# Hybrid layer: gated linear attention, spatial gating unit, output projection, residual

A Trainium2 kernel in Tile, and a series of changes to it. Each change is traced through the code, then its result is given.

The kernel normalises and transposes `x` into `hTh` and `hTl`, runs gated linear attention over four heads in 128-token blocks, then a spatial gating unit, and finally an output projection with a post-norm and the residual. The matmuls of `proj_tok`, `proj_col`, `attend`, `product_h` and `product` use operands that `split` divides into a high and a low F32R part, and `mm3` adds three of their products in a PSUM bank of the eight-slot `ps` tag. The gating and output products use block sums of a seven-product scheme; the sums of `w_out` are formed early, one unit of `units` at a time through the one-slot tiles `wb` and `wh`, and parked in the DRAM tile `wo_d` for `right`. Heads are software-pipelined: `later` queues closures such as `products`, `attend` and `out`, and `tick`, called twice per projection, traces them between matmuls. Dependencies between accesses of the same tile, and the release of a slot after its last accessor, order the engines and the DMA queues.

## The inputs

The reference program's inputs, by name, type and shape:

~~~text
x: float32 [1, 1024, 1024]
pre_norm_g: float32 [1, 1024]
w_in: float32 [1, 1024, 6160]
w_a2: float32 [1, 16, 512]
b_a2: float32 [1, 512]
a_ln_g: float32 [1, 1024]
a_ln_b: float32 [1, 1024]
a_w_s: float32 [1, 8, 128, 128]
a_b_s: float32 [1, 8, 128]
b_norm_g: float32 [1, 1024]
w_out: float32 [1, 2048, 1024]
post_norm_g: float32 [1, 1024]
~~~

## The kernel

This version passes the check below.

~~~python
from contextlib import ExitStack
import concourse.bass as bass
import concourse.tile as tile
from concourse import mybir
from concourse.masks import make_identity
from concourse._compat import with_exitstack
F32 = mybir.dt.float32
F32R = mybir.dt.float32r
U8 = mybir.dt.uint8
AF = mybir.ActivationFunctionType
ALU = mybir.AluOpType
PSUM = bass.MemoryType.PSUM
P = 128
S = 1024
D = 1024
NT = S // P
KT = D // P
H = 4
DK = 128
DV = 256
G = 8
CH = 64
TAU = 16.0
EPS = 1e-6
C_U, C_V, C_G = 0, 1024, 2048
C_Q, C_K, C_BV, C_BG, C_LR = 3072, 3584, 4096, 5120, 6144
RANK = 16
@with_exitstack
def hybrid_layer(
    ctx: ExitStack,
    tc: tile.TileContext,
    x: bass.AP,
    pre_g: bass.AP,
    w_in: bass.AP,
    w_a2: bass.AP,
    b_a2: bass.AP,
    ln_g: bass.AP,
    ln_b: bass.AP,
    w_s: bass.AP,
    b_s: bass.AP,
    bn_g: bass.AP,
    w_out: bass.AP,
    post_g: bass.AP,
    out: bass.AP,
):
    nc = tc.nc
    x, out = x[0], out[0]
    pre_g, w_in, w_a2, b_a2 = pre_g[0], w_in[0], w_a2[0], b_a2[0]
    ln_g, ln_b, w_s, b_s = ln_g[0], ln_b[0], w_s[0], b_s[0]
    bn_g, w_out, post_g = bn_g[0], w_out[0], post_g[0]
    def row_bc(v, n):
        return v.rearrange("(o n) -> o n", o=1).to_broadcast([P, n])
    const = ctx.enter_context(tc.tile_pool(name="const", bufs=1))
    wts = ctx.enter_context(tc.tile_pool(name="wts", bufs=1))
    dram = ctx.enter_context(tc.tile_pool(name="dram", bufs=1, space=bass.MemoryType.DRAM))
    hps = ctx.enter_context(ExitStack())
    hp = hps.enter_context(tc.tile_pool(name="hp", bufs=1, side="right", reuse_waits="tile"))
    mixs = ctx.enter_context(ExitStack())
    mixp = mixs.enter_context(tc.tile_pool(name="mixp", bufs=1))
    psum = ctx.enter_context(tc.tile_pool(name="psum", bufs=8, space=PSUM))
    def bank():
        return psum.tile([P, 512], F32, tag="ps", name="ps")
    pending = []
    def later(fn, n=1):
        pending.append([n, fn])
    def tick():
        due = []
        for p in list(pending):
            p[0] -= 1
            if p[0] <= 0:
                pending.remove(p)
                due.append(p[1])
        for fn in due:
            fn()
    ident = const.tile([P, P], F32, name="ident")
    make_identity(nc, ident)
    LINE = 32
    neghalf = const.tile([P, LINE], F32, name="neghalf")
    nc.vector.memset(neghalf, -0.5)
    def rsqrt(dst, mean, more=None):
        if more is None:
            nc.gpsimd.tensor_scalar(out=dst, in0=mean, scalar1=EPS, scalar2=None, op0=ALU.add)
        else:
            nc.gpsimd.tensor_scalar(
                out=dst, in0=mean, scalar1=EPS, scalar2=more, op0=ALU.add, op1=ALU.add
            )
        nc.gpsimd.tensor_tensor(out=dst, in0=dst, in1=neghalf[:, : dst.shape[-1]], op=ALU.pow)
    def split(hi, lo, src, eng=None):
        nc.scalar.copy(out=hi, in_=src)
        return (eng or nc.vector).tensor_tensor(out=lo, in0=src, in1=hi.bitcast(F32), op=ALU.subtract)
    def mm3(ps, a, b, start, stop, goes_on=False):
        how = {"skip_group_check": True} if goes_on else {}
        nc.tensor.matmul(ps, a[0], b[0], start=start, stop=False, **how)
        nc.tensor.matmul(ps, a[0], b[1], start=False, stop=False, **how)
        nc.tensor.matmul(ps, a[1], b[0], start=False, stop=stop, **how)
    W = 512
    def granule(shape):
        g = wts.tile([P, 2] + shape, F32R, tag="gr", name="gr", bufs=4)
        return g[:, 0], g[:, 1]
    def raw_tile(shape):
        return wts.tile([P] + shape, F32, tag="raw", name="raw", bufs=3)
    def block_a(cols, before=lambda k2: None, fine=False, early=0):
        got = []
        for k2 in range(KT // 2):
            before(k2)
            raw = raw_tile([2, W])
            c = 0
            for c0, n in cols:
                (nc.scalar if k2 < early else nc.sync).dma_start(
                    raw[:, :, c : c + n],
                    w_in[k2 * 256 : (k2 + 1) * 256, c0 : c0 + n].rearrange("(k p) c -> p k c", p=P),
                )
                c += n
            hi, lo = granule([2, W])
            if fine:
                for j in range(2):
                    split(hi[:, j], lo[:, j], raw[:, j])
            else:
                split(hi, lo, raw)
            got += [(hi[:, j], lo[:, j]) for j in range(2)]
        return got
    def block_b(cols):
        got = []
        for k4 in range(KT // 4):
            raw = raw_tile([4, 256])
            for i, c0 in enumerate(cols):
                nc.sync.dma_start(
                    raw[:, :, i * P : (i + 1) * P],
                    w_in[k4 * 512 : (k4 + 1) * 512, c0 : c0 + P].rearrange("(k p) c -> p k c", p=P),
                )
            hi, lo = granule([4, 256])
            split(hi, lo, raw)
            got += [(hi[:, j], lo[:, j]) for j in range(4)]
        return got
    hTh, hTl = (
        [hp.tile([P, 4, S], F32R, tag="q", name="hT", bufs=4) for _ in range(2)] for _ in range(2)
    )
    hp.tile([P, 56], F32, name="pad")
    def hT(k, cols):
        return hTh[k // 4][:, k % 4, cols], hTl[k // 4][:, k % 4, cols]
    def proj_tok(ts, blk):
        ps = [bank() for _ in ts]
        for k, w in enumerate(blk):
            for p, t in zip(ps, ts):
                mm3(p, hT(k, slice(t * P, (t + 1) * P)), w, k == 0, k == KT - 1)
            if k % 4 == 3:
                tick()
        return ps
    def proj_col(hf, blk, i):
        ps = bank()
        for k, (wh, wl) in enumerate(blk):
            c = slice(i * P, (i + 1) * P)
            mm3(ps, (wh[:, c], wl[:, c]), hT(k, slice(hf * 512, (hf + 1) * 512)), k == 0, k == KT - 1)
            if k % 4 == 3:
                tick()
        return ps
    def slot_b(shape, dt=F32):
        return mixp.tile(shape, dt, tag="mixB", name="mixB", bufs=3)
    v0, sg0 = slot_b([P, NT, DV]), slot_b([P, NT, DV])
    lr_raw = const.tile([P, KT, RANK], F32, name="lr_raw")
    def evac_gate(sg, src, bg):
        nc.scalar.activation(out=sg, in_=src, func=AF.Silu)
        nc.gpsimd.tensor_tensor(out=sg, in0=sg, in1=bg, op=ALU.mult)
    def first_block(ts):
        for t, p in zip(ts, proj_tok(ts, blk)):
            nc.scalar.copy(out=v0[:, t], in_=p[:, 0:DV])
            evac_gate(sg0[:, t], p[:, DV:], bg0)
    wo_d = dram.tile([8, 4, P, 2 * W], F32, name="wo_d")
    def wout_sums(j, half):
        b = mixp.tile([P, 4, 256], F32, tag="wb", name="wb")
        hi = mixp.tile([P, 4, 256], F32R, tag="wh", name="wh")
        for i, (row, col) in enumerate(((8, 0), (8, 1), (0, 0), (0, 1))):
            c = col * W + half * 256
            nc.sync.dma_start(b[:, i], w_out[(row + j) * P : (row + j + 1) * P, c : c + 256])
        def sums():
            sub = lambda out, a, c: nc.vector.tensor_tensor(out=out, in0=a, in1=c, op=ALU.subtract)
            sub(b[:, 0], b[:, 1], b[:, 0])
            sub(b[:, 1], b[:, 3], b[:, 1])
            sub(b[:, 3], b[:, 3], b[:, 0])
            sub(b[:, 2], b[:, 2], b[:, 3])
            split(hi, b.bitcast(F32R), b)
            for part, c in ((hi.bitcast(F32), half * 256), (b, W + half * 256)):
                nc.sync.dma_start(wo_d[j, :, :, c : c + 256].rearrange("i p c -> p i c"), part)
        return sums
    units = [(j, half) for j in range(8) for half in range(2)]
    def next_unit(after):
        if units:
            sums = wout_sums(*units.pop(0))
            with tc.issue_after(after.ins):
                sums()
    with tc.tile_pool(name="pre", bufs=2) as pre:
        xts = {}
        def load(t, n=1):
            xts[t] = pre.tile([P, D], F32, tag="xt", name="xt", bufs=3)
            for i in range(n):
                c = slice(i * D // n, (i + 1) * D // n)
                nc.sync.dma_start(xts[t][:, c], x[t * P : (t + 1) * P, c])
        def prep(t):
            xt = xts.pop(t)
            h = pre.tile([P, D], F32, tag="h", name="h", bufs=2)
            ss = pre.tile([P, LINE], F32, tag="ss", name="ss", bufs=3)
            halves = [slice(j * W, (j + 1) * W) for j in range(2)]
            if t == 0:
                for j, c in enumerate(halves):
                    nc.scalar.activation(
                        out=h[:, c], in_=xt[:, c], func=AF.Square, scale=D ** -0.5, accum_out=ss[:, j : j + 1]
                    )
            else:
                nc.scalar.activation(out=h, in_=xt, func=AF.Square, scale=D ** -0.5, accum_out=ss[:, 0:1])
            rstd = ss[:, 0:1]
            rsqrt(rstd, rstd, ss[:, 1:2] if t == 0 else None)
            for j, c in enumerate(halves):
                nc.vector.scalar_tensor_tensor(
                    out=h[:, c], in0=xt[:, c], scalar=rstd, in1=gain[:, c], op0=ALU.mult, op1=ALU.mult
                )
                pt = bank()
                for k in range(4):
                    kk = 4 * j + k
                    nc.tensor.transpose(pt[:, k * P : (k + 1) * P], h[:, kk * P : (kk + 1) * P], ident)
                ts = slice(t * P, (t + 1) * P)
                last = split(hTh[j][:, :, ts], hTl[j][:, :, ts], pt.rearrange("p (k c) -> p k c", k=4))
            return last
        load(0, 2)
        gain = pre.tile([P, D], F32, name="gain", bufs=1)
        nc.sync.dma_start(gain, row_bc(pre_g, D))
        prep(0)
        blk = block_a(
            ((C_BV, DV), (C_BG, DV)), lambda k2: load(1) if k2 == 2 else None, fine=True, early=2
        )
        load(2)
        bg0 = const.tile([P, DV], F32, tag="bg", name="bg0")
        nc.gpsimd.dma_start(bg0, row_bc(bn_g[0:DV], DV))
        nc.sync.dma_start(
            lr_raw, w_in[:, C_LR : C_LR + RANK].rearrange("(k p) c -> p k c", p=P)
        )
        for t in range(NT - 2):
            first_block((t,))
            if t + 3 < NT:
                load(t + 3)
            if t == 0:
                prep(1)
            last = prep(t + 2)
            if t >= 1:
                next_unit(last)
    mix_d = dram.tile([2 * H, P, S], F32, name="mix_d")
    with tc.tile_pool(name="gla", bufs=1) as gp:
        causal = gp.tile([P, P], F32, tag="ks", name="causal")
        nc.gpsimd.memset(causal, 1.0)
        nc.gpsimd.affine_select(
            out=causal, in_=causal, pattern=[[1, P]], base=0, channel_multiplier=-1,
            compare_op=ALU.is_ge, fill=0.0,
        )
        causal_m = gp.tile([P, 4, P], U8, name="causal_m")
        for j in range(4):
            nc.vector.tensor_copy(causal_m[:, j], causal)
        seg = gp.tile([P, 512], F32, name="seg")
        nc.vector.memset(seg, 1.0)
        nc.vector.memset(seg.rearrange("p (n c) -> p n c", c=CH)[:, :, 0:1], 0.0)
        w2_raw = gp.tile([P, 512], F32, tag="ks", name="w2_raw")
        nc.gpsimd.memset(w2_raw, 0.0)
        for i in range(4):
            nc.gpsimd.dma_start(w2_raw[32 * i : 32 * i + RANK], w_a2)
        w2 = gp.tile([P, H * DK], F32R, name="w2")
        nc.scalar.copy(out=w2, in_=w2_raw)
        nc.vector.tensor_tensor(
            out=w2[32:64], in0=w2_raw[32:64], in1=w2[32:64].bitcast(F32), op=ALU.subtract
        )
        ba = gp.tile([P, LINE], F32, name="ba")[:, 0:H]
        nc.gpsimd.dma_start(ba, b_a2.rearrange("(h p) -> p h", p=P))
        scm = gp.tile([P, 4, P], F32, name="scm")
        nc.gpsimd.memset(scm, 0.0)
        w_lr = [gp.tile([P, 4, P], F32R, tag="sc" + i, name="w_lr", bufs=2) for i in "hl"]
        for r, w in enumerate(w_lr):
            nc.gpsimd.memset(w.bitcast(F32), 0.0)
            src = lr_raw[:, 4 * r : 4 * r + 4]
            for i in (0, 1, 3):
                nc.scalar.copy(out=w[:, :, 32 * i : 32 * i + RANK], in_=src)
            nc.gpsimd.tensor_tensor(
                out=w[:, :, 64 : 64 + RANK], in0=src, in1=w[:, :, 0:RANK].bitcast(F32), op=ALU.subtract
            )
        lrT = gp.tile([P, S], F32R, name="lrT")
        for hf in range(2):
            first_block((NT - 2 + hf,))
            pl = bank()
            c = slice(hf * 512, (hf + 1) * 512)
            for k in range(KT):
                for i, part in enumerate(hT(k, c)):
                    nc.tensor.matmul(
                        pl, w_lr[k // 4][:, k % 4], part,
                        start=(k == 0 and i == 0), stop=(k == KT - 1 and i == 1),
                    )
            nc.scalar.copy(out=lrT[:, c], in_=pl)
            nc.vector.tensor_tensor(
                out=lrT[96:128, c], in0=pl[96:128], in1=lrT[96:128, c].bitcast(F32), op=ALU.subtract
            )
        tt = nc.vector.tensor_tensor
        stt = nc.vector.scalar_tensor_tensor
        sc_q = DK ** -0.5
        def gates(hd, hf):
            pz = bank()
            nc.tensor.matmul(
                pz, w2[:, hd * DK : (hd + 1) * DK], lrT[:, hf * 512 : (hf + 1) * 512],
                start=True, stop=True,
            )
            bias = ba[:, hd : hd + 1]
            f = gp.tile([P, 8, CH], F32, tag="f", name="f")
            sp = f.rearrange("p n c -> p (n c)")
            nc.scalar.activation(out=sp, in_=pz, func=AF.Abs, bias=bias)
            m = gp.tile([P, 8, CH], F32, tag="m", name="m")
            mf = m.rearrange("p n c -> p (n c)")
            nc.vector.tensor_scalar(
                out=mf, in0=pz, scalar1=bias, scalar2=0.0, op0=ALU.add, op1=ALU.min
            )
            nc.scalar.activation(out=sp, in_=sp, func=AF.Exp, scale=-1.0)
            nc.scalar.activation(out=sp, in_=sp, func=AF.Ln, bias=1.0)
            tt(out=mf, in0=mf, in1=sp, op=ALU.subtract)
            b = gp.tile([P, 8, CH], F32, tag="b", name="b")
            nc.vector.tensor_tensor_scan(
                out=b.rearrange("p n c -> p (n c)"), data0=seg, data1=mf, initial=0.0,
                op0=ALU.mult, op1=ALU.add,
            )
            d = gp.tile([P, 8, CH], F32, tag="d", name="d")
            tt(
                out=d, in0=b, in1=b[:, :, CH // 2 - 1 : CH // 2].to_broadcast([P, 8, CH]),
                op=ALU.subtract,
            )
            nc.gpsimd.tensor_tensor(
                out=f, in0=b[:, :, CH - 1 : CH].to_broadcast([P, 8, CH]), in1=b, op=ALU.subtract
            )
            ke = gp.tile([P, 8, CH], F32, tag="ke", name="ke")
            nc.scalar.activation(out=ke, in_=d, func=AF.Exp, scale=-1.0 / TAU)
            nc.scalar.activation(out=d, in_=d, func=AF.Exp, scale=1.0 / TAU)
            nc.scalar.activation(out=b, in_=b, func=AF.Exp, scale=1.0 / TAU)
            nc.scalar.activation(out=f, in_=f, func=AF.Exp, scale=1.0 / TAU)
            dec = gp.tile([P, LINE, 1], F32, tag="dec", name="dec", bufs=2)[:, 0:8]
            nc.vector.tensor_copy(dec, b[:, :, CH - 1 : CH])
            dec2 = gp.tile([P, LINE, 1], F32, tag="dec2", name="dec2", bufs=3)[:, 0:4]
            tt(out=dec2, in0=dec[:, 0::2], in1=dec[:, 1::2], op=ALU.mult)
            return b, d, f, ke, dec, dec2, m
        def parts(tag, shape, bufs):
            return [gp.tile(shape, F32R, tag=tag + i, name=tag + i, bufs=bufs) for i in "hl"]
        def qk(hd, got, ahead=None):
            blk = block_b((C_Q + hd * DK, C_K + hd * DK))
            for hf in range(2):
                b, d, f, ke, dec, dec2, m = ahead if ahead and hf == 0 else gates(hd, hf)
                pk = proj_col(hf, blk, 1).rearrange("p (n c) -> p n c", c=CH)
                ks = gp.tile([P, 8, CH], F32, tag="ks", name="ks")
                tt(out=ke, in0=pk, in1=ke, op=ALU.mult)
                tt(out=ks[:, 1::2], in0=pk[:, 1::2], in1=f[:, 1::2], op=ALU.mult)
                tt(out=f[:, 0::2], in0=pk[:, 0::2], in1=f[:, 0::2], op=ALU.mult)
                tt(out=ks[:, 0::2], in0=f[:, 0::2], in1=dec[:, 1::2].to_broadcast([P, 4, CH]), op=ALU.mult)
                qs = m
                pq = proj_col(hf, blk, 0).rearrange("p (n c) -> p n c", c=CH)
                stt(out=d, in0=pq, scalar=sc_q, in1=d, op0=ALU.mult, op1=ALU.mult)
                stt(out=qs[:, 0::2], in0=pq[:, 0::2], scalar=sc_q, in1=b[:, 0::2], op0=ALU.mult, op1=ALU.mult)
                stt(out=b[:, 1::2], in0=pq[:, 1::2], scalar=sc_q, in1=b[:, 1::2], op0=ALU.mult, op1=ALU.mult)
                tt(out=qs[:, 1::2], in0=b[:, 1::2], in1=dec[:, 0::2].to_broadcast([P, 4, CH]), op=ALU.mult)
                qsp = parts("qs", [P, 4, P], 2)
                split(*[p.rearrange("p j c -> p (j c)") for p in qsp], qs.rearrange("p n c -> p (n c)"), nc.gpsimd)
                kst, sc = parts("kst", [P, 4, DK], 2), parts("sc", [P, 4, P], 2)
                def products(b=b, d=d, f=f, ke=ke, ks=ks, kst=kst, sc=sc):
                    pc = bank().rearrange("p (j c) -> p j c", j=4)
                    for j in range(4):
                        c0, c1 = 2 * j, 2 * j + 1
                        nc.tensor.matmul(pc[0:64, j, 0:64], ke[:, c0], d[:, c0], start=True, stop=True)
                        nc.tensor.matmul(pc[64:128, j, 64:128], ke[:, c1], d[:, c1], start=True, stop=True)
                        nc.tensor.matmul(pc[0:64, j, 64:128], f[:, c0], b[:, c1], start=True, stop=True)
                    nc.vector.copy_predicated(scm[0:64], causal_m[0:64], pc[0:64])
                    nc.vector.copy_predicated(
                        scm[64:128, :, 64:128], causal_m[64:128, :, 64:128], pc[64:128, :, 64:128]
                    )
                    split(*sc, scm, nc.gpsimd)
                    pt = bank()
                    for j in range(4):
                        nc.tensor.transpose(
                            pt[:, j * P : (j + 1) * P],
                            ks[:, 2 * j : 2 * j + 2].rearrange("p n c -> p (n c)"), ident,
                        )
                    split(*kst, pt.rearrange("p (j c) -> p j c", j=4))
                later(products, 2 if hf == 0 else 3)
                got.append((qsp, kst, sc, dec2))
        def attend(hd, t, got, v, sg, cur):
            qsp, kst, sc, dec2 = got[t // 4]
            j = t % 4
            po = bank()
            o = po[:, 0:DV]
            prev = cur.get("parts")
            if t < NT - 1:
                pn = bank()[:, 0:DV]
                mm3(pn, [k[:, j] for k in kst], v, True, True)
                if t == 0:
                    cur["st"] = gp.tile([P, DV], F32, tag="st", name="st")
                    nc.vector.tensor_copy(cur["st"], pn)
                else:
                    stt(
                        out=cur["st"], in0=cur["st"], scalar=dec2[:, j], in1=pn,
                        op0=ALU.mult, op1=ALU.add,
                    )
                cur["parts"] = parts("st", [P, DV], 2)
                split(*cur["parts"], cur["st"])
            mm3(o, [s[:, j] for s in sc], v, True, t == 0)
            if t > 0:
                mm3(o, [q[:, j] for q in qsp], prev, False, True)
            e = t % 2
            if e == 0:
                cur["og"] = gp.tile([P, 2, DV], F32, tag="og", name="og", bufs=2)
                cur["oss"] = gp.tile([P, LINE], F32, tag="oss", name="oss", bufs=2)[:, 0:2]
            og, oss = cur["og"], cur["oss"]
            nc.scalar.activation(
                out=og[:, e], in_=o, func=AF.Square, scale=DV ** -0.5, accum_out=oss[:, e : e + 1]
            )
            tt(out=og[:, e], in0=o, in1=sg, op=ALU.mult)
            if e == 1:
                rsqrt(oss, oss)
                for i in range(2):
                    nc.vector.tensor_scalar_mul(og[:, i], og[:, i], oss[:, i : i + 1])
                def out(t=t, og=og, mx=cur["mx"], hd=hd):
                    pt = bank()
                    ptv = pt.rearrange("p (e t c) -> p e t c", t=2, e=2)
                    for i in range(2):
                        for k in range(2):
                            nc.tensor.transpose(ptv[:, k, i], og[:, i, k * P : (k + 1) * P], ident)
                    nc.scalar.copy(
                        out=mx[:, :, (t - 1) * P : (t + 1) * P],
                        in_=pt.rearrange("p (e n) -> p e n", e=2),
                    )
                    if t % 4 == 3:
                        c = slice((t - 3) * P, (t + 1) * P)
                        nc.gpsimd.dma_start(
                            mix_d[2 * hd : 2 * hd + 2, :, c].rearrange("e p c -> p e c"), mx[:, :, c]
                        )
                later(out, 4 if t == NT - 1 else 3)
        def new_mix():
            return {"mx": slot_b([P, 2, S])}
        got = []
        qk(0, got)
        cur = new_mix()
        def first(t, got=got, cur=cur):
            v = parts("v", [P, DV], 2)
            split(*v, v0[:, t], nc.gpsimd)
            attend(0, t, got, v, sg0[:, t], cur)
        for t in range(NT):
            later(lambda t=t: first(t), 1 + t)
        ahead = None
        for hd in range(1, H):
            bg = const.tile([P, DV], F32, tag="bg", name="bg")
            nc.gpsimd.dma_start(bg, row_bc(bn_g[hd * DV : (hd + 1) * DV], DV))
            got = []
            qk(hd, got, ahead)
            cur = new_mix()
            blk = block_a(((C_BV + hd * DV, DV), (C_BG + hd * DV, DV)))
            for t in range(NT):
                (pv,) = proj_tok((t,), blk)
                v = parts("v", [P, DV], 2)
                evac = split(*v, pv[:, 0:DV])
                sg = gp.tile([P, DV], F32, tag="sg", name="sg", bufs=2)
                evac_gate(sg, pv[:, DV:], bg)
                later(lambda t=t, got=got, v=v, sg=sg, cur=cur, hd=hd: attend(hd, t, got, v, sg, cur))
                if t in (1, 2, 3, 4):
                    next_unit(evac)
                if t == 4 and hd < H - 1:
                    ahead = gates(hd + 1, 0)
        blk = block_a(((C_V, 512),))
        pv_first = []
        for t in range(2):
            pv_first += proj_tok((t,), blk)
    mixs.close()
    vnp = ctx.enter_context(tc.tile_pool(name="vnp", bufs=1))
    vn = [vnp.tile([P, NT, 256], F32, name=f"vn{j}") for j in range(4)]
    def mixed_a(g, hf):
        return vn[g // 2][:, 4 * hf : 4 * hf + 4, (g % 2) * P : (g % 2 + 1) * P]
    with tc.tile_pool(name="sgu", bufs=1) as sp_:
        ht = {
            i: [sp_.tile([P, 4, W], F32R, name=f"ht{i}{p}") for p in "hl"] for i in ("1", "2", "-4")
        }
        for i, kh, hf in (("b11", 0, 0), ("b12", 0, 1), ("3", 0, 1), ("b21", 1, 0), ("b22", 1, 1)):
            ht[i] = [p[kh][:, :, hf * W : (hf + 1) * W] for p in (hTh, hTl)]
        def wide():
            return sp_.tile([P, W], F32, tag="u", name="u", bufs=4)
        vtt = nc.vector.tensor_tensor
        def whole(name, k):
            x = wide()
            vtt(out=x, in0=ht[name][0][:, k].bitcast(F32), in1=ht[name][1][:, k].bitcast(F32), op=ALU.add)
            return x
        def minus(a, b, out):
            vtt(out=out, in0=a, in1=b, op=ALU.subtract)
        def sums_h(k):
            part = lambda i: [p[:, k] for p in ht[i]]
            b11, b12 = whole("b11", k), whole("b12", k)
            minus(b12, b11, b12)
            split(*part("1"), b12)
            b22 = whole("b22", k)
            minus(b22, b12, b22)
            split(*part("2"), b22)
            b21 = whole("b21", k)
            minus(b21, b22, b21)
            split(*part("-4"), b21)
        def third_sum_h(k):
            b22, b12 = whole("b22", k), whole("b12", k)
            minus(b22, b12, b22)
            split(*[p[:, k] for p in ht["3"]], b22)
        sums_at = ((0, 5), (0, 7), (1, 1), (1, 3))
        wsr = wts.tile([P, G, P], F32, tag="raw", name="wsr", bufs=3)
        nc.gpsimd.dma_start(wsr, w_s.rearrange("g t s -> t g s"))
        nc.gpsimd.affine_select(
            out=wsr, in_=wsr, pattern=[[0, G], [-1, P]], base=0, channel_multiplier=1,
            compare_op=ALU.is_ge, fill=0.0,
        )
        q = sp_.tile([P, G, P], F32, name="q")
        nc.gpsimd.dma_start(
            q.rearrange("p g t -> p (g t)"), row_bc(b_s.rearrange("g t -> (g t)"), G * P)
        )
        gb = sp_.tile([P, 4, G], F32, name="gb")
        nc.gpsimd.dma_start(gb[:, 0], ln_g.rearrange("(g p) -> p g", p=P))
        nc.gpsimd.dma_start(gb[:, 1], ln_b.rearrange("(g p) -> p g", p=P))
        stats = sp_.tile([P, NT, 4, 6], F32, name="stats")
        wsT = sp_.tile([P, G, P], F32, name="wsT")
        for i in range(2):
            if i == 1:
                blk = block_a(((C_V + 512, 512),))
            for n, t in enumerate(range(NT) if i == 0 else (4, 5, 6, 7, 0, 1, 2, 3)):
                pv = pv_first[t] if i == 0 and t < 2 else proj_tok((t,), blk)[0]
                for j in range(2):
                    vt = vn[2 * i + j][:, t]
                    nc.scalar.activation(out=vt, in_=pv[:, j * 256 : (j + 1) * 256], func=AF.Gelu)
                    nc.vector.bn_stats(out=stats[:, t, 2 * i + j], in_=vt)
                if (i, n) == (0, 4):
                    for r in range(2):
                        pt = bank()
                        for g in range(4):
                            nc.tensor.transpose(pt[:, g * P : (g + 1) * P], wsr[:, 4 * r + g], ident)
                        nc.scalar.copy(
                            out=wsT[:, 4 * r : 4 * r + 4], in_=pt.rearrange("p (g c) -> p g c", g=4)
                        )
                if (i, n) in sums_at:
                    sums_h(sums_at.index((i, n)))
                if i == 1 and n >= 4:
                    third_sum_h(n - 4)
                if (i, n) == (1, 2):
                    ones = wide()[:, 0:P]
                    nc.vector.memset(ones, 1.0)
                    for r in range(2):
                        pt = bank()
                        nc.tensor.matmul(
                            pt, ones, wsT[:, 4 * r : 4 * r + 4].rearrange("p g t -> p (g t)"),
                            start=True, stop=True,
                        )
                        for g in range(4 * r, 4 * r + 4):
                            nc.vector.scalar_tensor_tensor(
                                out=q[:, g], in0=pt[:, (g % 4) * P : (g % 4 + 1) * P],
                                scalar=gb[:, 1, g : g + 1], in1=q[:, g], op0=ALU.mult, op1=ALU.add,
                            )
        mv = sp_.tile([P, NT, 4], F32, name="mv")[:, :, 0:2]
        for t in range(NT):
            nc.vector.bn_aggr(out=mv[:, t], in_=stats[:, t].rearrange("p a b -> p (a b)"))
        rs = sp_.tile([P, LINE, 1], F32, name="rs")[:, 0:NT]
        rsqrt(rs.rearrange("p t o -> p (t o)"), mv[:, :, 1])
        def norm(j):
            for t in range(NT):
                nc.vector.tensor_scalar(
                    out=vn[j][:, t], in0=vn[j][:, t], scalar1=mv[:, t, 0:1], scalar2=rs[:, t],
                    op0=ALU.subtract, op1=ALU.mult,
                )
        def gating(g):
            for hf in range(2):
                pt = bank().rearrange("p (c t) -> p c t", c=4)
                part = mixed_a(g, hf)
                for c in range(4):
                    nc.tensor.matmul(pt[:, c], part[:, c], wsT[:, g], start=True, stop=True)
                nc.vector.scalar_tensor_tensor(
                    out=part, in0=pt, scalar=gb[:, 0, g : g + 1],
                    in1=q[:, g : g + 1].to_broadcast([P, 4, P]), op0=ALU.mult, op1=ALU.add,
                )
                for u in waiting.pop((g, hf), []):
                    nc.vector.tensor_tensor(out=part, in0=part, in1=u, op=ALU.mult)
            ready.add(g)
        def block_s(g):
            cols = (C_U + g * P, C_G + g * P)
            raws = []
            for kh in range(2):
                raw = raw_tile([4, 2, P])
                for i, c0 in enumerate(cols):
                    nc.sync.dma_start(
                        raw[:, :, i], w_in[kh * 512 : (kh + 1) * 512, c0 : c0 + P].rearrange("(k p) c -> p k c", p=P)
                    )
                raws.append(raw)
            (a11, a21), (a12, a22) = [[r[:, :, i] for i in range(2)] for r in raws]
            got = {}
            def pair(*names):
                hi, lo = granule([2, 4, P])
                for i, n in enumerate(names):
                    got[n] = (hi[:, i], lo[:, i])
                return hi, lo
            hi, lo = pair("a11", "a12")
            split(hi[:, 0], lo[:, 0], a11)
            split(hi[:, 1], lo[:, 1], a12)
            s = raw_tile([2, 4, P])
            vtt(out=s[:, 1], in0=a21, in1=a22, op=ALU.add)
            minus(s[:, 1], a11, s[:, 0])
            split(*pair("s2", "s1"), s)
            minus(a12, s[:, 0], a12)
            minus(a11, a21, a11)
            hi, lo = pair("s3", "s4")
            split(hi[:, 0], lo[:, 0], a11)
            split(hi[:, 1], lo[:, 1], a12)
            hi, lo = pair("a22", "")
            split(hi[:, 0], lo[:, 0], a22)
            return got
        def product_h(ps, a, b, first):
            for k in range(4):
                mm3(ps, [p[:, k] for p in a], [p[:, k] for p in b], first and k == 0, k == 3, not first)
            tick()
        waiting, ready = {}, set()
        norm(0)
        for g in range(G):
            a = block_s(g)
            bx, bz, bw = bank(), bank(), bank()
            done = {}
            def give(hf, u, g=g):
                if g in ready:
                    part = mixed_a(g, hf)
                    vtt(out=part, in0=part, in1=u.rearrange("p (c t) -> p c t", c=4), op=ALU.mult)
                else:
                    waiting.setdefault((g, hf), []).append(u.rearrange("p (c t) -> p c t", c=4))
            product_h(bx, a["a11"], ht["b11"], True)
            c11 = wide()
            nc.scalar.copy(out=c11, in_=bx)
            product_h(bz, a["a12"], ht["b21"], True)
            vtt(out=c11, in0=bz, in1=c11, op=ALU.add)
            if g >= 1:
                gating(g)
            product_h(bx, a["s2"], ht["2"], False)
            c12 = wide()
            nc.scalar.copy(out=c12, in_=bx)
            product_h(bw, a["s1"], ht["1"], True)
            c22 = wide()
            nc.scalar.copy(out=c22, in_=bw)
            product_h(bx, a["s3"], ht["3"], False)
            vtt(out=c22, in0=bx, in1=c22, op=ALU.add)
            if g == 0:
                gating(0)
            product_h(bw, a["s4"], ht["b22"], False)
            vtt(out=c12, in0=bw, in1=c12, op=ALU.add)
            for hf, c in enumerate((c11, c12)):
                nc.scalar.activation(out=c, in_=c, func=AF.Gelu)
                give(hf, c)
            if g in (0, 1, 2):
                norm(g + 1)
            product_h(bx, a["a22"], ht["-4"], False)
            nc.scalar.activation(out=c22, in_=c22, func=AF.Silu)
            give(1, c22)
            c21 = wide()
            nc.scalar.activation(out=c21, in_=bx, func=AF.Silu)
            give(0, c21)
        first_raw = raw_tile([2, W])
        nc.sync.dma_start(first_raw, mix_d[0:2, :, 0:512].rearrange("j p c -> p j c"))
        first_a = granule([2, 4, P])
        split(*[p.rearrange("p j t c -> p j (t c)") for p in first_a], first_raw)
    hps.close()
    with tc.tile_pool(name="outp", bufs=1, side="right", reuse_waits="tile") as op:
        vtt = nc.vector.tensor_tensor
        small = op.tile([P, 4 * LINE], F32, name="small")
        pog = op.tile([P, D], F32, name="pog")
        nc.gpsimd.dma_start(pog, row_bc(post_g, D))
        a12, a22 = ([mixed_a(j, hf) for j in range(8)] for hf in range(2))
        a11 = []
        a21 = []
        def from_mix(j, hf):
            a = op.tile([P, 4, P], F32, name=f"a{hf}{j}")
            nc.sync.dma_start(
                a.rearrange("p t c -> p (t c)"), mix_d[j, :, hf * 512 : (hf + 1) * 512]
            )
            return a
        def left(j, what):
            if what == "a11":
                a11.append(from_mix(j, 0))
                return a11[j]
            if what == "s1":
                a21.append(from_mix(j, 1))
                vtt(out=a21[j], in0=a21[j], in1=a22[j], op=ALU.add)
                return a21[j]
            if what == "s2":
                vtt(out=a11[j], in0=a21[j], in1=a11[j], op=ALU.subtract)
                return a11[j]
            if what == "s4":
                vtt(out=a21[j], in0=a12[j], in1=a11[j], op=ALU.subtract)
                return a21[j]
            if what == "s3":
                vtt(out=a11[j], in0=a22[j], in1=a11[j], op=ALU.subtract)
                return a11[j]
            return {"a12": a12, "a22": a22}[what][j]
        loads = []
        sums_at = {"t1": 0, "t3": 1, "-t4": 2, "t2": 3}
        blocks_at = {"b11": (8, 0), "b21": (0, 0), "b22": (0, 1)}
        def right(j, what):
            if what in sums_at:
                g = wts.tile([P, 2, 2, W], F32R, tag="gr", name="gr", bufs=4)
                loads.append(
                    nc.sync.dma_start(
                        g.rearrange("p k h c -> p k (h c)").bitcast(F32),
                        wo_d[j : j + 2, sums_at[what]].rearrange("k p c -> p k c"),
                    )
                )
                return [(g[:, i, 0], g[:, i, 1]) for i in range(2)]
            row, col = blocks_at[what]
            raw = raw_tile([2, W])
            r = slice((row + j) * P, (row + j + 2) * P)
            nc.sync.dma_start(
                raw, w_out[r, col * W : (col + 1) * W].rearrange("(k p) c -> p k c", p=P)
            )
            hi, lo = granule([2, W])
            split(hi, lo, raw)
            return [(hi[:, i], lo[:, i]) for i in range(2)]
        def product(ps, l, r, first, done=None):
            held = []
            for j in range(8):
                if j % 2 == 0:
                    b = right(j, r)
                if l == "a11" and j < 2:
                    a11.append(from_mix(j, 0))
                    a = [p[:, j] for p in first_a]
                else:
                    a = tuple(op.tile([P, 4, P], F32R, tag="a" + i, name="a" + i, bufs=6) for i in "hl")
                    split(*a, left(j, l))
                held.append((j, a, b[j % 2]))
                if done and j in (4, 5, 6):
                    continue
                for t in range(4):
                    for i, a, bb in held:
                        mm3(ps[t], [m[:, t] for m in a], bb, first and i == 0, i == 7, not first)
                    if done and j == 7:
                        done(t)
                held = []
        def sum_sq(ss, src):
            junk = op.tile([P, W], F32, tag="junk", name="junk")
            nc.scalar.activation(
                out=junk, in_=src, func=AF.Square, scale=D ** -0.5, accum_out=ss
            )
        C0, C1 = slice(0, W), slice(W, D)
        y = [[op.tile([P, D], F32, name=f"y{hf}{t}") for t in range(4)] for hf in range(2)]
        ss = [[small[:, 8 * hf + 2 * t : 8 * hf + 2 * t + 2] for t in range(4)] for hf in range(2)]
        def residual(hf, t):
            xr = op.tile([P, D], F32, tag="xr", name="xr", bufs=4)
            with tc.issue_after(loads[-1].ins):
                nc.sync.dma_start(xr, x[(4 * hf + t) * P : (4 * hf + t + 1) * P, :])
            return xr
        def finish(hf, t, xr, pieces):
            r = slice((4 * hf + t) * P, (4 * hf + t + 1) * P)
            rstd = small[:, 16 + 4 * hf + t : 17 + 4 * hf + t]
            rsqrt(rstd, ss[hf][t][:, 0:1], ss[hf][t][:, 1:2])
            for i, c in enumerate(pieces):
                nc.vector.scalar_tensor_tensor(
                    out=y[hf][t][:, c], in0=y[hf][t][:, c], scalar=rstd, in1=xr[:, c],
                    op0=ALU.mult, op1=ALU.add,
                )
                (nc.sync, nc.scalar)[i % 2].dma_start(out[r, c], y[hf][t][:, c])
        u = [bank() for _ in range(4)]
        product(u, "a11", "b11", True)
        for t in range(4):
            nc.scalar.copy(out=y[0][t][:, C0], in_=u[t])
        v = [bank() for _ in range(4)]
        product(v, "s1", "t1", True)
        for t in range(4):
            nc.scalar.copy(out=y[1][t][:, C1], in_=v[t])
        product(u, "s2", "t2", False)
        for t in range(4):
            nc.scalar.copy(out=y[0][t][:, C1], in_=u[t])
        product(v, "s4", "b22", False)
        for t in range(4):
            vtt(out=y[0][t][:, C1], in0=v[t], in1=y[0][t][:, C1], op=ALU.add)
            sum_sq(ss[0][t][:, 1:2], y[0][t][:, C1])
        product(u, "s3", "t3", False)
        xrs = [residual(0, t) for t in range(4)]
        op.tile([P, 56], F32, name="pad")
        for t in range(4):
            vtt(out=y[1][t][:, C1], in0=u[t], in1=y[1][t][:, C1], op=ALU.add)
            sum_sq(ss[1][t][:, 1:2], y[1][t][:, C1])
            vtt(out=y[1][t][:, C1], in0=y[1][t][:, C1], in1=pog[:, C1], op=ALU.mult)
        v = [bank() for _ in range(4)]
        product(v, "a12", "b21", True)
        for t in range(4):
            vtt(out=y[0][t][:, C0], in0=v[t], in1=y[0][t][:, C0], op=ALU.add)
            sum_sq(ss[0][t][:, 0:1], y[0][t][:, C0])
            vtt(out=y[0][t], in0=y[0][t], in1=pog, op=ALU.mult)
            finish(0, t, xrs[t], (slice(0, D),))
        xrs = [residual(1, t) for t in range(4)]
        def done(t):
            sum_sq(ss[1][t][:, 0:1], u[t])
            vtt(out=y[1][t][:, C0], in0=u[t], in1=pog[:, C0], op=ALU.mult)
            finish(1, t, xrs[t], (C1, C0))
        product(u, "a22", "-t4", False, done)
_INS = ["x", "pre_norm_g", "w_in", "w_a2", "b_a2", "a_ln_g", "a_ln_b", "a_w_s", "a_b_s",
        "b_norm_g", "w_out", "post_norm_g"]
def kernel(**inputs):
    import numpy as _np
    import concourse.bacc as _bacc
    import concourse.tile as _tile
    from concourse import mybir as _mybir
    from concourse.bass_utils import run_bass_kernel_spmd as _run
    nc = _bacc.Bacc("TRN2", target_bir_lowering=False, num_devices=1)
    arrays, args = {}, []
    for name in _INS:
        a = _np.ascontiguousarray(inputs[name])
        arrays[f"in_{name}_dram"] = a
        args.append(nc.dram_tensor(f"in_{name}_dram", a.shape, _mybir.dt.from_np(a.dtype), kind="ExternalInput").ap())
    args.append(nc.dram_tensor("out_0_dram", (1, S, D), F32, kind="ExternalOutput").ap())
    with _tile.TileContext(nc, schedule_with_timeline_sim=True) as tc:
        hybrid_layer(tc, *args)
    r = _run(nc, [arrays], core_ids=[0])
    return r.results[0]["out_0_dram"]
~~~

## The check

Each version is built for the chip and then run in the instruction-level simulator with its race detector on. The run must end, and the outputs must be finite and agree with the reference within bounds. A version can fail by a data race (a PSUM bank conflict among them), a semaphore race, a deadlock, NaN or inf, wrong values, a read of memory that it has not written, or a refusal by the build. The simulator fills memory that was never written with NaN and refuses most reads of bytes that still belong to an earlier tile. Tile gives a tile its slot at its first write; tiles of one tag take their slots in the order in which the code first writes them, while other ready work may be reordered; a deadlock over slots is found when the kernel is built.

## Change 1, to the kernel above

~~~diff
--- before.py
+++ after.py
@@ -446,7 +446,7 @@
             bg = const.tile([P, DV], F32, tag="bg", name="bg")
             nc.gpsimd.dma_start(bg, row_bc(bn_g[hd * DV : (hd + 1) * DV], DV))
             got = []
-            qk(hd, got, ahead)
+            qk(hd, got)
             cur = new_mix()
             blk = block_a(((C_BV + hd * DV, DV), (C_BG + hd * DV, DV)))
             for t in range(NT):
~~~

The call in the head loop becomes `qk(hd, got)`, so the set that `gates(hd + 1, 0)` builds at `t == 4` is no longer passed on and `qk` builds its own. Two things are to be checked: whether the single slots of `f`, `m`, `b`, `d` and `ke` are released by the unused set before the second one, and whether the three `dec2` slots cover every value `attend` still reads.

`f`, `m`, `b`, `d` and `ke` come from a pool with `bufs=1`. The set built at `t == 4` is written and read only inside `gates`; `b`, for example, ends at the copy into `dec`. Of the set before it, that of `hf == 1`, `m` is last read inside `qk`, and the other four by `products`, queued with count 3. At two ticks per projection it fires on the first tick of token 1, before `t == 4`. The unused set therefore gets its slots, and its own instructions release them for the `gates(hd, hf)` that `qk` calls next.

`dec2` has three slots, first written in the order hf 0, hf 1, unused set. This head's hf 0 is free for the next head's hf 0: its last reader, `attend(hd, 3)`, is traced on the first tick of token 4. This hf 1 is last read by `attend(hd, 6)` during token 7, ahead of the next hf 1; `if t < NT - 1` keeps token 7 from reading it. Head 0 builds no unused set, so `gates(1, 1)` needs its hf 0 and the unused set of head 1 needs its hf 1: `first(3)` fires on the fourth tick of `qk(1, ...)`, before `gates(1, 1)` is called, and `first(6)` on the seventh, before token 4 of head 1. No live value loses its slot.

Verdict: it passes the check.

Result: the version passed the check.

## Change 2, on top of change 1

~~~diff
--- before.py
+++ after.py
@@ -165,29 +165,6 @@
         for t, p in zip(ts, proj_tok(ts, blk)):
             nc.scalar.copy(out=v0[:, t], in_=p[:, 0:DV])
             evac_gate(sg0[:, t], p[:, DV:], bg0)
-    wo_d = dram.tile([8, 4, P, 2 * W], F32, name="wo_d")
-    def wout_sums(j, half):
-        b = mixp.tile([P, 4, 256], F32, tag="wb", name="wb")
-        hi = mixp.tile([P, 4, 256], F32R, tag="wh", name="wh")
-        for i, (row, col) in enumerate(((8, 0), (8, 1), (0, 0), (0, 1))):
-            c = col * W + half * 256
-            nc.sync.dma_start(b[:, i], w_out[(row + j) * P : (row + j + 1) * P, c : c + 256])
-        def sums():
-            sub = lambda out, a, c: nc.vector.tensor_tensor(out=out, in0=a, in1=c, op=ALU.subtract)
-            sub(b[:, 0], b[:, 1], b[:, 0])
-            sub(b[:, 1], b[:, 3], b[:, 1])
-            sub(b[:, 3], b[:, 3], b[:, 0])
-            sub(b[:, 2], b[:, 2], b[:, 3])
-            split(hi, b.bitcast(F32R), b)
-            for part, c in ((hi.bitcast(F32), half * 256), (b, W + half * 256)):
-                nc.sync.dma_start(wo_d[j, :, :, c : c + 256].rearrange("i p c -> p i c"), part)
-        return sums
-    units = [(j, half) for j in range(8) for half in range(2)]
-    def next_unit(after):
-        if units:
-            sums = wout_sums(*units.pop(0))
-            with tc.issue_after(after.ins):
-                sums()
     with tc.tile_pool(name="pre", bufs=2) as pre:
         xts = {}
         def load(t, n=1):
@@ -218,8 +195,7 @@
                     kk = 4 * j + k
                     nc.tensor.transpose(pt[:, k * P : (k + 1) * P], h[:, kk * P : (kk + 1) * P], ident)
                 ts = slice(t * P, (t + 1) * P)
-                last = split(hTh[j][:, :, ts], hTl[j][:, :, ts], pt.rearrange("p (k c) -> p k c", k=4))
-            return last
+                split(hTh[j][:, :, ts], hTl[j][:, :, ts], pt.rearrange("p (k c) -> p k c", k=4))
         load(0, 2)
         gain = pre.tile([P, D], F32, name="gain", bufs=1)
         nc.sync.dma_start(gain, row_bc(pre_g, D))
@@ -239,10 +215,25 @@
                 load(t + 3)
             if t == 0:
                 prep(1)
-            last = prep(t + 2)
-            if t >= 1:
-                next_unit(last)
+            prep(t + 2)
     mix_d = dram.tile([2 * H, P, S], F32, name="mix_d")
+    wo_d = dram.tile([8, 4, P, 2 * W], F32, name="wo_d")
+    def wout_sums(j, half):
+        b = mixp.tile([P, 4, 256], F32, tag="wb", name="wb")
+        hi = mixp.tile([P, 4, 256], F32R, tag="wh", name="wh")
+        for i, (row, col) in enumerate(((8, 0), (8, 1), (0, 0), (0, 1))):
+            c = col * W + half * 256
+            nc.sync.dma_start(b[:, i], w_out[(row + j) * P : (row + j + 1) * P, c : c + 256])
+        def sums():
+            sub = lambda out, a, c: nc.vector.tensor_tensor(out=out, in0=a, in1=c, op=ALU.subtract)
+            sub(b[:, 0], b[:, 1], b[:, 0])
+            sub(b[:, 1], b[:, 3], b[:, 1])
+            sub(b[:, 3], b[:, 3], b[:, 0])
+            sub(b[:, 2], b[:, 2], b[:, 3])
+            split(hi, b.bitcast(F32R), b)
+            for part, c in ((hi.bitcast(F32), half * 256), (b, W + half * 256)):
+                nc.sync.dma_start(wo_d[j, :, :, c : c + 256].rearrange("i p c -> p i c"), part)
+        return sums
     with tc.tile_pool(name="gla", bufs=1) as gp:
         causal = gp.tile([P, P], F32, tag="ks", name="causal")
         nc.gpsimd.memset(causal, 1.0)
@@ -339,10 +330,10 @@
             return b, d, f, ke, dec, dec2, m
         def parts(tag, shape, bufs):
             return [gp.tile(shape, F32R, tag=tag + i, name=tag + i, bufs=bufs) for i in "hl"]
-        def qk(hd, got, ahead=None):
+        def qk(hd, got):
             blk = block_b((C_Q + hd * DK, C_K + hd * DK))
             for hf in range(2):
-                b, d, f, ke, dec, dec2, m = ahead if ahead and hf == 0 else gates(hd, hf)
+                b, d, f, ke, dec, dec2, m = gates(hd, hf)
                 pk = proj_col(hf, blk, 1).rearrange("p (n c) -> p n c", c=CH)
                 ks = gp.tile([P, 8, CH], F32, tag="ks", name="ks")
                 tt(out=ke, in0=pk, in1=ke, op=ALU.mult)
@@ -441,7 +432,7 @@
             attend(0, t, got, v, sg0[:, t], cur)
         for t in range(NT):
             later(lambda t=t: first(t), 1 + t)
-        ahead = None
+        units = [(j, half) for j in range(8) for half in range(2)]
         for hd in range(1, H):
             bg = const.tile([P, DV], F32, tag="bg", name="bg")
             nc.gpsimd.dma_start(bg, row_bc(bn_g[hd * DV : (hd + 1) * DV], DV))
@@ -456,10 +447,10 @@
                 sg = gp.tile([P, DV], F32, tag="sg", name="sg", bufs=2)
                 evac_gate(sg, pv[:, DV:], bg)
                 later(lambda t=t, got=got, v=v, sg=sg, cur=cur, hd=hd: attend(hd, t, got, v, sg, cur))
-                if t in (1, 2, 3, 4):
-                    next_unit(evac)
-                if t == 4 and hd < H - 1:
-                    ahead = gates(hd + 1, 0)
+                if t in range(1, 7) and units:
+                    sums = wout_sums(*units.pop(0))
+                    with tc.issue_after(evac.ins):
+                        sums()
         blk = block_a(((C_V, 512),))
         pv_first = []
         for t in range(2):
@@ -689,17 +680,14 @@
                 vtt(out=a11[j], in0=a22[j], in1=a11[j], op=ALU.subtract)
                 return a11[j]
             return {"a12": a12, "a22": a22}[what][j]
-        loads = []
         sums_at = {"t1": 0, "t3": 1, "-t4": 2, "t2": 3}
         blocks_at = {"b11": (8, 0), "b21": (0, 0), "b22": (0, 1)}
         def right(j, what):
             if what in sums_at:
                 g = wts.tile([P, 2, 2, W], F32R, tag="gr", name="gr", bufs=4)
-                loads.append(
-                    nc.sync.dma_start(
-                        g.rearrange("p k h c -> p k (h c)").bitcast(F32),
-                        wo_d[j : j + 2, sums_at[what]].rearrange("k p c -> p k c"),
-                    )
+                nc.sync.dma_start(
+                    g.rearrange("p k h c -> p k (h c)").bitcast(F32),
+                    wo_d[j : j + 2, sums_at[what]].rearrange("k p c -> p k c"),
                 )
                 return [(g[:, i, 0], g[:, i, 1]) for i in range(2)]
             row, col = blocks_at[what]
@@ -741,8 +729,7 @@
         ss = [[small[:, 8 * hf + 2 * t : 8 * hf + 2 * t + 2] for t in range(4)] for hf in range(2)]
         def residual(hf, t):
             xr = op.tile([P, D], F32, tag="xr", name="xr", bufs=4)
-            with tc.issue_after(loads[-1].ins):
-                nc.sync.dma_start(xr, x[(4 * hf + t) * P : (4 * hf + t + 1) * P, :])
+            nc.gpsimd.dma_start(xr, x[(4 * hf + t) * P : (4 * hf + t + 1) * P, :])
             return xr
         def finish(hf, t, xr, pieces):
             r = slice((4 * hf + t) * P, (4 * hf + t + 1) * P)
~~~

All `wout_sums` units move into the head loop at `t in range(1, 7)`, the `ahead` gates go, and `residual` loads `xr` on the gpsimd queue without `issue_after`. Two things are to be checked: whether all sixteen entries of `units` are stored to `wo_d` before `right` reads it, and whether each `xr` load waits for its slot's earlier bytes without blocking the gpsimd work that frees them.

The guard `if t in range(1, 7) and units` admits six tokens in each of three heads, 18 chances for 16 units: heads 1 and 2 take six each, head 3 takes the last four at tokens 1 to 4. Each unit calls `sums()` at once. Two halves of one `j` write columns `half * 256` and `W + half * 256`, 4 x 256 = 1024 columns, for all four sums. `right` loads `wo_d` only in the output phase, and those loads depend on the stores through the tracked tile. Every byte it reads has been written.

`xr` has four slots. The first four loads take bytes that pools closed earlier may have held; every accessor of those bytes is traced before the loads, so none of them stands behind a load on gpsimd. The next four need `xr` of `residual(0, t)` released by the vector multiply-add of `finish(0, t, ...)`. That one needs `rstd` from the gpsimd `rsqrt` traced before it, so the `rsqrt` stands ahead of the load on the gpsimd queue. The later `rsqrt` calls of half 1 free nothing that these loads wait for.

Verdict: it passes the check.

Result: the version passed the check.

## Change 3, on top of change 2

~~~diff
--- before.py
+++ after.py
@@ -232,7 +232,7 @@
             sub(b[:, 2], b[:, 2], b[:, 3])
             split(hi, b.bitcast(F32R), b)
             for part, c in ((hi.bitcast(F32), half * 256), (b, W + half * 256)):
-                nc.sync.dma_start(wo_d[j, :, :, c : c + 256].rearrange("i p c -> p i c"), part)
+                nc.gpsimd.dma_start(wo_d[j, :, :, c : c + 256].rearrange("i p c -> p i c"), part)
         return sums
     with tc.tile_pool(name="gla", bufs=1) as gp:
         causal = gp.tile([P, P], F32, tag="ks", name="causal")
~~~

The two stores of each unit into `wo_d` are issued from `nc.gpsimd` instead of `nc.sync`. Two things are to be checked: whether the `nc.sync` loads of `wo_d` in `right` wait for the completion of the gpsimd stores, and whether `wb` and `wh`, with one slot each, stay held until those stores have read them, with no cycle of waits through the gpsimd queue.

`wo_d` is a tile of the `dram` pool, written by the two stores of a unit and read by `wo_d[j : j + 2, sums_at[what]]` in `right`. The first such load comes with `product(v, "s1", "t1", True)`, traced after all 16 units. The page "DMA: Bandwidth & Descriptors" of the Trainium skill says that placing two DMAs on a queue does not order them and that the full semaphore count means the data has landed. The tracked write-then-read dependency gives the sync load that wait, whichever engine issued the store.

The stores read `hi` and `b`, so they are accessors of `wh` and `wb`, and the next unit's loads and its copy into `wh` wait for them. The store of `hi` waits for the scalar copy in `split(hi, b.bitcast(F32R), b)` and the store of `b` for the vector subtraction there; both need that unit's four sync loads and the vector subtractions placed behind `evac`. `evac` needs `pv` and a `v` slot freed by `attend` of token `t - 2`, all traced earlier. None of this needs gpsimd work behind the store, so the chain only runs forward.

Verdict: it passes the check.

Result: the version passed the check.

## Change 4, to the kernel above

~~~diff
--- before.py
+++ after.py
@@ -239,10 +239,25 @@
                 load(t + 3)
             if t == 0:
                 prep(1)
-            last = prep(t + 2)
-            if t >= 1:
-                next_unit(last)
+            prep(t + 2)
     mix_d = dram.tile([2 * H, P, S], F32, name="mix_d")
+    wo_d = dram.tile([8, 4, P, 2 * W], F32, name="wo_d")
+    def wout_sums(j, half):
+        b = mixp.tile([P, 4, 256], F32, tag="wb", name="wb")
+        hi = mixp.tile([P, 4, 256], F32R, tag="wh", name="wh")
+        for i, (row, col) in enumerate(((8, 0), (8, 1), (0, 0), (0, 1))):
+            c = col * W + half * 256
+            nc.sync.dma_start(b[:, i], w_out[(row + j) * P : (row + j + 1) * P, c : c + 256])
+        def sums():
+            sub = lambda out, a, c: nc.vector.tensor_tensor(out=out, in0=a, in1=c, op=ALU.subtract)
+            sub(b[:, 0], b[:, 1], b[:, 0])
+            sub(b[:, 1], b[:, 3], b[:, 1])
+            sub(b[:, 3], b[:, 3], b[:, 0])
+            sub(b[:, 2], b[:, 2], b[:, 3])
+            split(hi, b.bitcast(F32R), b)
+            for part, c in ((hi.bitcast(F32), half * 256), (b, W + half * 256)):
+                nc.sync.dma_start(wo_d[j, :, :, c : c + 256].rearrange("i p c -> p i c"), part)
+        return sums
     with tc.tile_pool(name="gla", bufs=1) as gp:
         causal = gp.tile([P, P], F32, tag="ks", name="causal")
         nc.gpsimd.memset(causal, 1.0)
~~~

The `next_unit` call in the first token loop is dropped, and `wo_d` and `wout_sums` are defined a second time after `mix_d`. Two things are to be checked: whether the `next_unit` calls left in the head loop store all sixteen entries of `units` before `right` reads `wo_d`, and whether `next_unit` and `right` use the same `wo_d` although two tiles carry that name with `bufs=1`.

`units` holds 8 x 2 = 16 entries, ordered by `j` and then `half`. With the call in the first token loop gone, the only calls of `next_unit` stand under `if t in (1, 2, 3, 4):` in `for hd in range(1, H)`: 4 tokens x 3 heads = 12. Each pops one entry, which covers `j` from 0 to 5. The entries (6, 0), (6, 1), (7, 0) and (7, 1) stay in the list, and `wo_d[6]` and `wo_d[7]` are never stored.

`wo_d` and `wout_sums` are local names of `hybrid_layer`, looked up when the closures run. By the head loop both are rebound, so `next_unit`, `sums` and `right` all use the second tile; the first is never written and takes no slot. The duplicate name does no harm.

In `product(v, "s1", "t1", True)`, `right` loads `wo_d[j : j + 2, 0]` at `j` 0, 2, 4 and 6. The first three pairs were stored. The fourth, `wo_d[6:8, 0]`, consists wholly of unwritten memory.

Verdict: it produces NaN or inf.

Result: the version produced NaN or inf.

~~~text
NonfiniteError: wo_d_484 has 262144 nan elements, 100%
~~~

## Change 5, on top of change 2

~~~diff
--- before.py
+++ after.py
@@ -87,7 +87,7 @@
         nc.gpsimd.tensor_tensor(out=dst, in0=dst, in1=neghalf[:, : dst.shape[-1]], op=ALU.pow)
     def split(hi, lo, src, eng=None):
         nc.scalar.copy(out=hi, in_=src)
-        return (eng or nc.vector).tensor_tensor(out=lo, in0=src, in1=hi.bitcast(F32), op=ALU.subtract)
+        (eng or nc.vector).tensor_tensor(out=lo, in0=src, in1=hi.bitcast(F32), op=ALU.subtract)
     def mm3(ps, a, b, start, stop, goes_on=False):
         how = {"skip_group_check": True} if goes_on else {}
         nc.tensor.matmul(ps, a[0], b[0], start=start, stop=False, **how)
@@ -232,7 +232,7 @@
             sub(b[:, 2], b[:, 2], b[:, 3])
             split(hi, b.bitcast(F32R), b)
             for part, c in ((hi.bitcast(F32), half * 256), (b, W + half * 256)):
-                nc.sync.dma_start(wo_d[j, :, :, c : c + 256].rearrange("i p c -> p i c"), part)
+                nc.gpsimd.dma_start(wo_d[j, :, :, c : c + 256].rearrange("i p c -> p i c"), part)
         return sums
     with tc.tile_pool(name="gla", bufs=1) as gp:
         causal = gp.tile([P, P], F32, tag="ks", name="causal")
@@ -433,6 +433,7 @@
         for t in range(NT):
             later(lambda t=t: first(t), 1 + t)
         units = [(j, half) for j in range(8) for half in range(2)]
+        sums = None
         for hd in range(1, H):
             bg = const.tile([P, DV], F32, tag="bg", name="bg")
             nc.gpsimd.dma_start(bg, row_bc(bn_g[hd * DV : (hd + 1) * DV], DV))
@@ -443,14 +444,13 @@
             for t in range(NT):
                 (pv,) = proj_tok((t,), blk)
                 v = parts("v", [P, DV], 2)
-                evac = split(*v, pv[:, 0:DV])
+                split(*v, pv[:, 0:DV])
                 sg = gp.tile([P, DV], F32, tag="sg", name="sg", bufs=2)
                 evac_gate(sg, pv[:, DV:], bg)
                 later(lambda t=t, got=got, v=v, sg=sg, cur=cur, hd=hd: attend(hd, t, got, v, sg, cur))
-                if t in range(1, 7) and units:
-                    sums = wout_sums(*units.pop(0))
-                    with tc.issue_after(evac.ins):
-                        sums()
+                if sums:
+                    sums()
+                sums = wout_sums(*units.pop(0)) if t < 6 and units else None
         blk = block_a(((C_V, 512),))
         pv_first = []
         for t in range(2):
~~~

`split` returns nothing, the `wo_d` stores go to gpsimd, and each unit's loads are issued one token before its `sums()`, without `issue_after`. Two things are to be checked: whether every one of the sixteen `units` has its `sums()` called before `right` reads `wo_d`, and whether the single `wb` and `wh` slots pass from unit to unit with no load overtaking the previous unit's stores.

After its projection each token runs `if sums: sums()` and then `wout_sums(*units.pop(0)) if t < 6 and units else None`. In a head, while `units` lasts, tokens 0 to 5 issue loads and tokens 1 to 6 run the matching `sums()`; token 6 leaves `sums` at `None`, so nothing is dropped at a head's end. Heads 1 and 2 handle six units each. Head 3 loads the last four at tokens 0 to 3 and sums the last at token 4, where `units` is empty. That makes 16, all traced before `right` exists.

`wb` and `wh` have one slot each. Within a token the order is `sums()` of one unit, with its two gpsimd stores, then the four sync loads of the next. Those loads are the first writes of a new `wb`, which gets the slot only when every accessor of the old one, stores included, is done. The new `wh` is first written by the scalar copy in `split` and waits for the old store of `hi` alike. `sums()` needs the loads traced a token earlier and the `wh` slot of the unit before, so dropping `issue_after` removes no data dependency and the chain stays acyclic.

Verdict: it passes the check.

Result: the version passed the check.

## Change 6, on top of change 2

~~~diff
--- before.py
+++ after.py
@@ -87,7 +87,7 @@
         nc.gpsimd.tensor_tensor(out=dst, in0=dst, in1=neghalf[:, : dst.shape[-1]], op=ALU.pow)
     def split(hi, lo, src, eng=None):
         nc.scalar.copy(out=hi, in_=src)
-        return (eng or nc.vector).tensor_tensor(out=lo, in0=src, in1=hi.bitcast(F32), op=ALU.subtract)
+        (eng or nc.vector).tensor_tensor(out=lo, in0=src, in1=hi.bitcast(F32), op=ALU.subtract)
     def mm3(ps, a, b, start, stop, goes_on=False):
         how = {"skip_group_check": True} if goes_on else {}
         nc.tensor.matmul(ps, a[0], b[0], start=start, stop=False, **how)
@@ -165,6 +165,29 @@
         for t, p in zip(ts, proj_tok(ts, blk)):
             nc.scalar.copy(out=v0[:, t], in_=p[:, 0:DV])
             evac_gate(sg0[:, t], p[:, DV:], bg0)
+    wo_d = dram.tile([8, 4, P, 2 * W], F32, name="wo_d")
+    def wout_sums(j, half):
+        b = mixp.tile([P, 4, 256], F32, tag="wb", name="wb")
+        hi = mixp.tile([P, 4, 256], F32R, tag="wh", name="wh")
+        for i, (row, col) in enumerate(((8, 0), (8, 1), (0, 0), (0, 1))):
+            c = col * W + half * 256
+            nc.sync.dma_start(b[:, i], w_out[(row + j) * P : (row + j + 1) * P, c : c + 256])
+        def sums():
+            sub = lambda out, a, c: nc.vector.tensor_tensor(out=out, in0=a, in1=c, op=ALU.subtract)
+            sub(b[:, 0], b[:, 1], b[:, 0])
+            sub(b[:, 1], b[:, 3], b[:, 1])
+            sub(b[:, 3], b[:, 3], b[:, 0])
+            sub(b[:, 2], b[:, 2], b[:, 3])
+            split(hi, b.bitcast(F32R), b)
+            for part, c in ((hi.bitcast(F32), half * 256), (b, W + half * 256)):
+                nc.sync.dma_start(wo_d[j, :, :, c : c + 256].rearrange("i p c -> p i c"), part)
+        return sums
+    units = [(j, half) for j in range(8) for half in range(2)]
+    def next_unit(after):
+        if units:
+            sums = wout_sums(*units.pop(0))
+            with tc.issue_after(after.ins):
+                sums()
     with tc.tile_pool(name="pre", bufs=2) as pre:
         xts = {}
         def load(t, n=1):
@@ -232,7 +255,7 @@
             sub(b[:, 2], b[:, 2], b[:, 3])
             split(hi, b.bitcast(F32R), b)
             for part, c in ((hi.bitcast(F32), half * 256), (b, W + half * 256)):
-                nc.sync.dma_start(wo_d[j, :, :, c : c + 256].rearrange("i p c -> p i c"), part)
+                nc.gpsimd.dma_start(wo_d[j, :, :, c : c + 256].rearrange("i p c -> p i c"), part)
         return sums
     with tc.tile_pool(name="gla", bufs=1) as gp:
         causal = gp.tile([P, P], F32, tag="ks", name="causal")
@@ -433,6 +456,7 @@
         for t in range(NT):
             later(lambda t=t: first(t), 1 + t)
         units = [(j, half) for j in range(8) for half in range(2)]
+        sums = None
         for hd in range(1, H):
             bg = const.tile([P, DV], F32, tag="bg", name="bg")
             nc.gpsimd.dma_start(bg, row_bc(bn_g[hd * DV : (hd + 1) * DV], DV))
@@ -443,14 +467,13 @@
             for t in range(NT):
                 (pv,) = proj_tok((t,), blk)
                 v = parts("v", [P, DV], 2)
-                evac = split(*v, pv[:, 0:DV])
+                split(*v, pv[:, 0:DV])
                 sg = gp.tile([P, DV], F32, tag="sg", name="sg", bufs=2)
                 evac_gate(sg, pv[:, DV:], bg)
                 later(lambda t=t, got=got, v=v, sg=sg, cur=cur, hd=hd: attend(hd, t, got, v, sg, cur))
-                if t in range(1, 7) and units:
-                    sums = wout_sums(*units.pop(0))
-                    with tc.issue_after(evac.ins):
-                        sums()
+                if sums:
+                    sums()
+                sums = wout_sums(*units.pop(0)) if t < 6 and units else None
         blk = block_a(((C_V, 512),))
         pv_first = []
         for t in range(2):
~~~

Earlier copies of `wo_d`, `wout_sums`, `units` and `next_unit` are added before the later definitions, `split` returns nothing, stores use gpsimd, and `sums()` runs one token after its loads. Two things are to be checked: whether the stores and `right` share one `wo_d` despite two tiles of that name with `bufs=1`, and whether all sixteen `units` are summed in turn through the single `wb` and `wh` slots.

`wo_d` and `wout_sums` are local names of `hybrid_layer`, and `sums` and `right` look them up when they run. The earlier tile is bound first, the one after `mix_d` replaces it, and nothing calls `wout_sums` or `next_unit` in between. Stores and loads therefore name the second tile. The first is never written, and the second needs no wait for it.

`units` is rebound to all 16 entries just before the head loop. While `units` lasts, tokens 0 to 5 of a head pop one and issue its loads, and the next token calls its `sums()`: six units in head 1, six in head 2, four in head 3, the last summed at token 4. A token traces `sums()` with its gpsimd stores before the next unit's sync loads. Those loads need the `wb` slot, released once the subtractions, the scalar copy and the store of `b` are done with the old tile; the copy into `wh` likewise waits for the store of `hi`. `split` has no caller left that uses a returned value. All of `wo_d` is written.

Verdict: it passes the check.

Result: the version passed the check.

## Change 7, on top of change 2

~~~diff
--- before.py
+++ after.py
@@ -87,7 +87,7 @@
         nc.gpsimd.tensor_tensor(out=dst, in0=dst, in1=neghalf[:, : dst.shape[-1]], op=ALU.pow)
     def split(hi, lo, src, eng=None):
         nc.scalar.copy(out=hi, in_=src)
-        return (eng or nc.vector).tensor_tensor(out=lo, in0=src, in1=hi.bitcast(F32), op=ALU.subtract)
+        (eng or nc.vector).tensor_tensor(out=lo, in0=src, in1=hi.bitcast(F32), op=ALU.subtract)
     def mm3(ps, a, b, start, stop, goes_on=False):
         how = {"skip_group_check": True} if goes_on else {}
         nc.tensor.matmul(ps, a[0], b[0], start=start, stop=False, **how)
@@ -433,6 +433,7 @@
         for t in range(NT):
             later(lambda t=t: first(t), 1 + t)
         units = [(j, half) for j in range(8) for half in range(2)]
+        sums = None
         for hd in range(1, H):
             bg = const.tile([P, DV], F32, tag="bg", name="bg")
             nc.gpsimd.dma_start(bg, row_bc(bn_g[hd * DV : (hd + 1) * DV], DV))
@@ -443,14 +444,13 @@
             for t in range(NT):
                 (pv,) = proj_tok((t,), blk)
                 v = parts("v", [P, DV], 2)
-                evac = split(*v, pv[:, 0:DV])
+                split(*v, pv[:, 0:DV])
                 sg = gp.tile([P, DV], F32, tag="sg", name="sg", bufs=2)
                 evac_gate(sg, pv[:, DV:], bg)
                 later(lambda t=t, got=got, v=v, sg=sg, cur=cur, hd=hd: attend(hd, t, got, v, sg, cur))
-                if t in range(1, 7) and units:
-                    sums = wout_sums(*units.pop(0))
-                    with tc.issue_after(evac.ins):
-                        sums()
+                if sums:
+                    sums()
+                sums = wout_sums(*units.pop(0)) if t < 6 and units else None
         blk = block_a(((C_V, 512),))
         pv_first = []
         for t in range(2):
~~~

`split` returns nothing, and each unit's `wout_sums` loads are issued one token ahead of its `sums()`, which no longer runs under `issue_after`; the stores stay on `nc.sync`. Two things are to be checked: whether the loop calls `sums()` for all sixteen `units` before `right` reads `wo_d`, and whether the sync queue's loads and stores through the single `wb` and `wh` slots form no cycle of waits.

A unit popped at one of tokens 0 to 5 has its `sums()` called at the next token, since `if sums:` stands before the line that rebinds `sums`. That gives 6 + 6 units in heads 1 and 2, and 4 in head 3, whose last `sums()` runs at token 4 with `units` empty. All 16 are stored before the output phase calls `right`, and token 6 of a head ends with `sums` at `None`.

On the sync queue the order per token is two stores of unit n, then four loads of unit n + 1. The stores wait for vector and scalar work of `sums()`, which needs the loads of unit n, issued one token earlier. The loads of n + 1 write a new `wb` and need the old one released, stores included. The Trainium skill's page "DMA: Bandwidth & Descriptors" warns that one queue does not order a later DMA behind an earlier one's completion; the slot wait is on that completion, so no load overwrites `b` early. Every wait points to earlier work: loads, sums, stores, next loads. No circle forms.

Verdict: it passes the check.

Result: the version passed the check.
